# A change to a kernel

A Trainium2 kernel in raw Bass. Each change is traced through the code before it is run; then its result is given, and at the end why.

## The inputs

From the reference program:

~~~python
D_MODEL = 2048
BATCH = 1
SEQ = 256
DEPTH = 1
SGU_WIDTH = D_MODEL // 2
SGU_CHUNK = 128
SGU_GROUPS = 8
SGU_GROUP_DIM = SGU_WIDTH // SGU_GROUPS
HY_WIDTH = D_MODEL // 2
HY_ORDER = 2
HY_SHORT = 3
HY_EMB = 33
HY_BANDS = (HY_EMB - 1) // 2
HY_FILTER_HIDDEN = 64
HY_DIRS = 2
HY_DECAY_TARGET = 1e-2
HY_FAST_DECAY = 0.3
HY_SLOW_DECAY = 1.5
HY_FILTER_INIT_SCALE = 0.05
N_BRANCHES = 2
D_FF = 4 * D_MODEL
IN_WIDTH = 2 * SGU_WIDTH + (HY_ORDER + 1) * HY_WIDTH + N_BRANCHES * D_MODEL
N_MOD = 6
DEEPNORM_ALPHA = (2.0 * DEPTH) ** 0.25
DEEPNORM_BETA = (8.0 * DEPTH) ** -0.25
LN_EPS = 1e-5
DEPTH_2 = 2
PLE_DIM = 256
POOL_EXPAND = 2
E_POOL = POOL_EXPAND * D_MODEL
POOL_WINDOWS = (2, 4, 8, 16)
N_POOL_GROUPS = len(POOL_WINDOWS)
G_POOL = E_POOL // N_POOL_GROUPS
N_HEADS = D_MODEL // 128
Q_RANK = 512
KV_RANK = 512
NOPE_DIM = 128
ROPE_DIM = 64
V_DIM = 128
QK_DIM = NOPE_DIM + ROPE_DIM
E_MLA = N_HEADS * V_DIM
ROPE_THETA = 10000.0
Q_BLOCK = 128
NEG_INF = -1e30
def setup_inputs(seed=0):
    out = dict(first_inputs(seed))
    for name, value in second_inputs(seed + 1).items():
        if name != "x":
            out[name + "_2"] = value
    return out
def setup_inputs(seed=0):
    import zlib
    import numpy as np
    out = dict(_drawn_inputs(seed))
    spreads = {}
    factors = {'b_ada': 4.589,
     'b_in': 8.0,
     'sgu_ln_g': 8.0,
     'sgu_ln_b': 8.0,
     'sgu_b': 8.0,
     'hy_conv_b': 8.0,
     'hy_w1': 5.372,
     'hy_b1': 8.0,
     'hy_w2': 4.528,
     'hy_b2': 8.0,
     'hy_freq': 8.0,
     'hy_w3': 4.513,
     'b_o': 4.278,
     'b_m1': 8.0,
     'b_m2': 3.976,
     'post_norm_2': 2.74,
     'pool_scale_2': 3.306,
     'mla_q_norm_2': 5.577,
     'mla_kv_norm_2': 3.804,
     'ple_norm_2': 23.172}
    for name, (base, spread) in spreads.items():
        noise = np.random.default_rng([zlib.crc32(name.encode()), seed]).standard_normal(out[name].shape)
        drawn = base * np.exp(spread * noise) if base else spread * noise
        out[name] = __import__('jax').numpy.asarray(drawn.astype(out[name].dtype))
    for name, factor in factors.items():
        out[name] = (out[name] * factor).astype(out[name].dtype)
    return out
~~~

## The kernel

This version passes the check below. Parts that the changes do not touch are left out, as marked.

~~~python
from contextlib import ExitStack
import math
import numpy as np
import concourse.bass as bass
from concourse import mybir
from concourse.alu_op_type import AluOpType as ALU
F32 = mybir.dt.float32
F32R = mybir.dt.float32r
I32 = mybir.dt.int32
ACT = mybir.ActivationFunctionType
AX = mybir.AxisListType
ds = bass.ds
P = 128
S = 256
D = 2048
KT = D // P
W1 = D // 2
FF = 4 * D
CH = 512
UNIT = 2048
HALF = UNIT // 2
SLOTS = 4
# ... lines 23 to 26 left out
NOPE, ROPE, VD = 128, 64, 128
# ... lines 28 to 30 left out
HID = 64
# ... lines 32 to 43 left out
    dft = np.stack([cos_tf, -sin_tf, (cos_tf / S).T, (-sin_tf / S).T])
# ... lines 45 to 53 left out
        for to in range(S):
# ... lines 55 to 57 left out
    freq = (10000.0 ** (-np.arange(0, ROPE, 2, dtype=np.float32) / ROPE))[None, :]
# ... lines 59 to 76 left out
        self.first, self.rounds, self.chunks = first, rounds, chunks
# ... lines 78 to 101 left out
    def half(self, i, j):
        return self._line(lambda r: 2 * self.kinds[:self.first + r * self.length + j].count("w"), i)
    def half_slot(self, j, half):
        return (2 * self.kinds[:self.first + j].count("w") + half) % SLOTS
# ... lines 106 to 108 left out
    for name, rounds, chunks in STREAM:
# ... lines 110 to 122 left out
def block_kernel(nc, a, out):
    ctx = ExitStack()
    ST = stages()
    def sem(name):
        return ctx.enter_context(nc.semaphore(name))
    ctx.enter_context(nc.sbuf_tensor("slab", [P, 207 * KB // 4], F32))
    def at(name, kb, shape, dt=F32):
        return nc.alloc_sbuf_tensor_at(name, [P, *shape], dt, offset=16512 + int(kb * KB))
    raw = [at(f"raw{i}", 8 * i, [UNIT]) for i in range(SLOTS)]
    w_hi = [at(f"w_hi{i}", 32 + 4 * i, [HALF], F32R) for i in range(SLOTS)]
    w_lo = [at(f"w_lo{i}", 48 + 4 * i, [HALF], F32R) for i in range(SLOTS)]
# ... lines 134 to 141 stand in the diff
    window = at("window", 140, [2, W1])
    w3 = at("w3", 148, [4 * W1])
# ... lines 144 to 151 left out
    spec_out = [at("spec_out0", 180, [4, CH]), at("spec_out1", 190, [4, CH])]
# ... lines 153 to 173 stand in the diff
    ln_b = at("ln_b", 160, [D])
# ... lines 175 to 212 left out
    y_fm = [at(f"y_fm{i}", 190 + 4 * i, [4, S]) for i in range(2)]
# ... lines 214 to 223 stand in the diff
    ones = at("ones", 204.125, [2])
# ... lines 225 to 233 left out
    freq = at("freq", 189, [ROPE // 2])
# ... lines 235 to 239 left out
    sm_max = at("sm_max", 206.75, [4, 2])
# ... lines 241 to 251 stand in the diff
    lo_split = sem("lo_split")
    first_done = sem("first_done")
    half_used = sem("half_used")
# ... lines 255 to 258 left out
    mod_ready = sem("mod_ready")
    pair_empty = sem("pair_empty")
    wide_empty = sem("wide_empty")
    fm_full = sem("fm_full")
    fm_empty = sem("fm_empty")
    fm_hi = sem("fm_hi")
    fm_lo = sem("fm_lo")
# ... lines 266 to 285 left out
    spec_stored = [sem(f"spec_stored{i}") for i in range(2)]
    bias_full = [sem(f"bias_full{i}") for i in range(2)]
# ... lines 288 to 293 left out
    std_ready = sem("std_ready")
# ... lines 295 to 311 stand in the diff
    hy_gated = sem("hy_gated")
    gate_sig = sem("gate_sig")
    gate_stored = [sem(f"gate_stored{i}") for i in range(2)]
    gate_loaded = [sem(f"gate_loaded{i}") for i in range(2)]
    mix_ready = sem("mix_ready")
    mix_turned = sem("mix_turned")
    x_again = sem("x_again")
# ... lines 319 to 359 left out
    o_ready = sem("o_ready")
# ... lines 361 to 367 stand in the diff
    IN_COLS = ([W1, W1 + CH, 0, CH] + [2 * W1 + W1 * part_n + CH * b for b in range(2) for part_n in range(3)] +
               [5 * W1 + CH * n for n in range(8)])
    def chunk_end(st, i, c):
        pattern = "".join(f + r for f, r in st.chunks[:c + 1])
        return st.half(i, pattern.rindex("w")) + 2
# ... lines 373 to 387 left out
    def _(sync):
        def load(st, i, j, src):
            slot = st.slot(j)
            kind = st.pattern[j]
# ... lines 392 to 399 left out
            dst = raw[slot][:, 0:size]
            if len(src.shape) == 3:
                dst = dst.rearrange("p (k n) -> p k n", k=src.shape[1])
            sync.dma_start(dst, src).then_inc(raw_full[slot], 16)
        def by_chunk(w, q, col, kts=4, width=CH):
# ... lines 405 to 408 left out
        def ada(n, block_n):
# ... lines 410 to 418 stand in the diff
        for i in range(8):
# ... lines 420 to 422 left out
        chunk = 0
        kk = 0
        for name in ("in_vu", "in_h", "in_h2", "in_g"):
            st = ST[name]
            for i in range(st.rounds):
                w = 0
                for j, kind in enumerate(st.pattern):
                    if kind == "a":
                        load(st, i, j, ada(kk % 16, 2 + kk // 16))
# ... lines 432 to 438 stand in the diff
        st = ST["mix"]
        w = b = 0
        for j, kind in enumerate(st.pattern):
# ... lines 442 to 448 left out
        def rows(st, w):
            rounds(sync, st, lambda i: [load(st, i, j, by_row(w, i * st.length + j)) for j in range(st.length)])
        st = ST["w_o"]
# ... lines 452 to 486 left out
        st = ST["pool_g"]
# ... lines 488 to 502 left out
        st = ST["mla_in"]
# ... lines 504 to 520 left out
    def _(pool):
        steps = [0]
        def then(ins):
            steps[0] += 1
            ins.then_inc(g_step, 1)
            pool.wait_ge(g_step, steps[0])
# ... lines 527 to 531 left out
        def start_acc(b):
            buf = acc[ADA_ACC[b]]
            nc.gpsimd.memset(buf[:], 0.0).then_inc(acc_zeroed, 1)
            pool.wait_ge(acc_zeroed, b + 1)
            col = ADA_COLS[b] * D
            pool.dma_start(buf[0:1, :], a["b_ada"][:, col:col + D]).then_inc(acc_ready[ADA_ACC[b]], 16)
# ... lines 538 to 540 left out
        for it in range(4):
# ... lines 542 to 545 left out
            nc.gpsimd.tensor_tensor(h_bwd[:], h_fwd[:], h_bwd[:], ALU.subtract).then_inc(filt_sum, 1)
        pool.wait_ge(spec_mm, 4)
        pool.dma_start(sgu_g[:], a["sgu_ln_g"][0].partition_broadcast(P)).then_inc(sgu_consts, 16)
# ... lines 549 to 626 stand in the diff
            for g in range(2):
# ... lines 628 to 633 stand in the diff
        pool.wait_ge(fm_full, 12)
        pool.wait_ge(mix_ready, 4)
        pool.dma_start(ln_g[:], a["ln1_g"][0].partition_broadcast(P)).then_inc(ln_consts, 16)
        pool.dma_start(ln_b[:], a["ln1_b"][0].partition_broadcast(P)).then_inc(ln_consts, 16)
        def pre_add(bias, gate, ready):
            then(nc.gpsimd.tensor_tensor(bias[:], bias[:], gate[:], ALU.mult))
            for t in range(2):
                then(nc.gpsimd.tensor_scalar(res[:, t], res[:, t], ALPHA, 1.0, ALU.mult, ALU.mult))
                nc.gpsimd.tensor_tensor(res[:, t], res[:, t], bias[:], ALU.add).then_inc(pre_ready, 1)
        pool.wait_ge(mod_ready, 4)
# ... lines 644 to 677 left out
        pool.wait_ge(fm_full, 67)
        pool.dma_start(post_g1[:], a["post_norm_2"][1].partition_broadcast(P)).then_inc(post_in[1], 16)
    @block.tensor
    def _(pe):
        mm = nc.tensor.matmul
        def products(st, i, j, half, kt, hi, lo, banks, first, last, tiles=(0, 1)):
            slot = st.half_slot(j, half)
            pe.wait_ge(lo_split, st.half(i, j) + half + 1)
            for c in range(2):
                wh, wl = (w[slot][:, c * CH:(c + 1) * CH] for w in (w_hi, w_lo))
                k = kt + c if isinstance(kt, int) else kt[0]
# ... lines 689 to 695 stand in the diff
            if 1 in tiles:
                ins.then_inc(half_used, 1)
            elif last and half == 1:
                ins.then_inc(first_done, 1)
        def pair(m):
# ... lines 701 to 707 stand in the diff
            kt = 0
            for kind in "".join(st.chunks[c]):
# ... lines 710 to 715 stand in the diff
            slot = g % 2 if slot is None else slot
            if not isinstance(g, int) or g >= 2:
                pe.wait_ge(fm_empty, g - 1)
            for k in range(4):
                for t in range(2):
                    ins = nc.tensor.transpose(fm_ps[slot][:, k, t * P:(t + 1) * P],
                                              src[:, t, (4 * q + k) * P:(4 * q + k + 1) * P], ident[:])
            ins.then_inc(fm_full, 1)
        def wide_products(st, s, hi, lo, kts, jit=False, kt0=0):
            def body(i):
                j = 0
                for c, kinds in enumerate(st.chunks):
# ... lines 728 to 734 left out
                    for q, tiles in ([(q, (0, 1)) for q in range(whole)] +
                                     [(q, (t,)) for t in range(2) for q in range(whole, len(loads))]):
                        kt = 4 * (c % 2) + q if jit else kt0 + 4 * n + q
# ... lines 738 to 747 left out
        def turn_heads(g, q):
# ... lines 749 to 753 left out
            ins.then_inc(fm_full, 1)
        def ada_sum(b, bank):
            pe.wait_ge(ada_added, 16 * (b + 1))
            for k in range(KT):
                ins = mm(ps[:, bank, k:k + 1], acc[ADA_ACC[b]][:, k * P:(k + 1) * P], ones[:, 0:1],
                         start=True, stop=True)
            ins.then_inc(ada_summed, 1)
# ... lines 761 to 766 stand in the diff
        mm(ps[0:HID, 0, 0:S], w1[0:EMB, :], feats[0:EMB, :], start=True, stop=True).then_inc(hid_mm, 1)
        pe.wait_ge(hid_sin, 1)
        mm(ps[0:HID, 0, 0:S], w2[0:HID, :], hid_arg[0:HID, :], start=True, stop=True).then_inc(hid_mm, 1)
# ... lines 770 to 776 left out
        for it in range(4):
# ... lines 778 to 780 left out
            for d in range(2):
                for t in range(2):
                    col = (2 * d + o) * W1 + c * CH
# ... lines 784 to 807 left out
        def first_chunk(st, groups, kts=KT):
            for g in range(4):
                pe.wait_ge(fm_lo, groups + g + 1)
# ... lines 811 to 814 left out
        st = ST["in_vu"]
        pe.wait_ge(mod_ready, 2)
        first_chunk(st, 0)
        chunk(st, 0, 1, 1, 1, x_hi, x_lo)
        chunk(st, 1, 0, 2, 2, x_hi, x_lo)
        chunk(st, 1, 1, 3, 3, x_hi, x_lo)
# ... lines 821 to 827 stand in the diff
                ins = mm(ps[:, 4 + 2 * t + g // 4, (g % 4) * P:(g % 4 + 1) * P], sgu_wT[:, g],
                         vu[:, 0, t, g * P:(g + 1) * P], start=True, stop=True)
# ... lines 830 to 881 stand in the diff
        pe.wait_ge(mix_ready, 4)
        turn(11, mixed[1], 0)
        pe.wait_ge(pair_empty, 26)
# ... lines 885 to 888 left out
        st = ST["w_o"]
        pe.wait_ge(mod_ready, 4)
        pe.wait_ge(fm_empty, 12)
# ... lines 892 to 897 left out
        st = ST["m1a"]
# ... lines 899 to 925 left out
        st = ST["pool_u"]
# ... lines 927 to 990 left out
        st = ST["mla_in"]
# ... lines 992 to 997 left out
        st = ST["k_pe"]
        pe.wait_ge(pair_empty, 71)
        for half in range(2):
# ... lines 1001 to 1012 left out
        for name, which, kts, m in (("w_uq", 0, 6, 73), ("w_ukv", 1, 8, 79)):
# ... lines 1014 to 1091 left out
    def _(act):
        steps = [0]
        def then(ins):
            steps[0] += 1
            ins.then_inc(s_step, 1)
            act.wait_ge(s_step, steps[0])
        def round_unit(st, i, j):
            for half in range(2):
                h = st.half(i, j) + half
                if half == 0:
                    act.wait_ge(raw_full[st.slot(j)], st.landed(i, j))
                if not isinstance(h, int) or h >= SLOTS:
                    act.wait_ge(half_used, h - (SLOTS - 1))
# ... lines 1105 to 1111 stand in the diff
            for c, (front, rest) in enumerate(st.chunks):
                for n, kind in enumerate(front + rest):
                    if n == len(front):
                        hook(i, c)
                    if kind == "w":
                        round_unit(st, i, j)
# ... lines 1118 to 1123 stand in the diff
            group_read(g, s, read)
            group_round(g, s, hi)
        def group_read(g, s, read):
            y = y_fm[s % 2]
# ... lines 1128 to 1134 stand in the diff
                for k in range(4):
                    ins = read(k, y[:, k], ps_g[:, k])
            ins.then_inc(fm_empty, 1)
        def group_round(g, s, hi):
            act.wait_ge(fm_empty, g + 1)
            nc.scalar.copy(hi, y_fm[s % 2][:]).then_inc(fm_hi, 1)
# ... lines 1141 to 1147 left out
        def rows(name):
            return a[name].rearrange("a (k p) -> (a k) p", p=P)
        vectors = [
            (ident[:], a["k_ident"]), (rows_a[0:64, :], rows("b_m1")), (rows_a[64:96, :], rows("pre_norm_2")),
            (rows_a[96:128, :], rows("ple_norm_2")), (pos_i[0:2, :], rows("positions_2")),
            (rows_b[0:32, :], rows("pool_scale_2")), (rows_b[32:36, :], rows("mla_q_norm_2")),
            (rows_b[36:40, :], rows("mla_kv_norm_2")), (rows_b[40:48, :], a["sgu_b"][0]),
# ... lines 1155 to 1160 stand in the diff
            (freq[:], a["k_freq"][0].partition_broadcast(P)), (w3[0:HID, :], a["hy_w3"][0]),
# ... lines 1162 to 1167 left out
        for dst, src in vectors:
            act.dma_start(dst, src).then_inc(vectors_in, 16)
        for n, (dst, src) in enumerate(matrices):
# ... lines 1171 to 1182 left out
        for it in range(4):
            act.wait_ge(spec_mm, it + 1)
            slot = 1 - it % 2
            if it >= 2:
                act.wait_ge(spec_stored[slot], 16)
            to = spec_out[slot][:].rearrange("p a n -> p (a n)")
# ... lines 1189 to 1191 left out
        def in_vu(i, c):
# ... lines 1193 to 1195 left out
            act.wait_ge(mod_ready, 2)
            act.wait_ge(spec_stored[1], 32)
            for q in range(4):
                group(q, q, x_hi[:, 4 * q:4 * q + 4, :], affine(mod[:, 1], mod[:, 0], q))
        def gelu(n):
            act.wait_ge(pair_empty, n + 1)
            part = vu[:, n // 2, :, (n % 2) * CH:(n % 2 + 1) * CH]
            nc.scalar.activation(part, part, ACT.Gelu).then_inc(gelu_done, 1)
# ... lines 1204 to 1233 stand in the diff
            act.wait_ge(gate_sig, n + 1)
            act.dma_start(gate_dram[:, n * CH:(n + 1) * CH].rearrange("(t p) n -> p t n", p=P), gate_out[n % 2][:]) \
                .then_inc(gate_stored[n % 2], 16)
        def in_g(i, c):
            n = 2 * i + c
# ... lines 1239 to 1259 stand in the diff
        run(ST["mix"], 0, mix_hook)
        st = ST["w_o"]
        run(st, 0, lambda i, c: [group(g, g, x_hi[:, 4 * (g - 8):4 * (g - 7), :], None) for g in (10, 11)]
# ... lines 1263 to 1271 left out
        def root_of_var(n):
            for t in range(2):
# ... lines 1274 to 1276 left out
                nc.scalar.activation(rstd[:, 0, t:t + 1], rstd[:, 0, t:t + 1], ACT.Sqrt, scale=1.0 / D,
                                     bias=eps[:, 1:2]).then_inc(std_ready, 1)
# ... lines 1279 to 1474 left out
    def _(dve):
        steps = [0]
        tt, tsc, stt = nc.vector.tensor_tensor, nc.vector.tensor_scalar, nc.vector.scalar_tensor_tensor
        def then(ins):
            steps[0] += 1
            ins.then_inc(v_step, 1)
            dve.wait_ge(v_step, steps[0])
# ... lines 1482 to 1498 left out
        def run(st, i, hook, ada=None, before=None):
            j = n_a = 0
            if before and isinstance(i, int) and i == 0:
                before()
            for c, (front, rest) in enumerate(st.chunks):
                for n, kind in enumerate(front + rest):
                    if n == len(front):
                        hook(i, c)
                    if kind == "w":
                        rest_unit(st, i, j)
                    else:
                        block_n, kk = ada(i, n_a)
                        add_ada(st, i, j, block_n, kk)
                        n_a += 1
                    j += 1
                if not rest:
                    hook(i, c)
        def no(i, c):
            pass
        def group_rest(s, hi, lo):
            dve.wait_ge(fm_hi, s + 1)
            tt(lo, y_fm[s % 2][:], hi.bitcast(F32), ALU.subtract).then_inc(fm_lo, 1)
        dve.wait_ge(vectors_in, 16 * N_VECTORS)
        nc.vector.tensor_copy(pos_f[0:2, :], pos_i[0:2, :]).then_inc(pos_ready, 1)
# ... lines 1523 to 1528 stand in the diff
        then(tt(cond[:], sig_c[:], fm_b[:, COL["c"]:COL["c"] + KT], ALU.mult))
        def sine_arg(buf, n, k):
            then(tsc(n, buf, INV_2PI, MAGIC, ALU.mult, ALU.add))
# ... lines 1532 to 1535 left out
        def hidden(layer):
            dve.wait_ge(hid_mm, layer + 1)
            bias = fm_b[0:HID, COL["b1"] + layer:COL["b1"] + layer + 1]
            freq = fm_b[0:HID, COL["freq"]:COL["freq"] + 1]
# ... lines 1540 to 1555 left out
        st = ST["ada"]
        for i in range(8):
# ... lines 1558 to 1563 left out
            if i == (1, 3, 4, 5)[3]:
                dve.wait_ge(ada_summed, 1)
# ... lines 1566 to 1572 stand in the diff
            if i or c:
# ... lines 1574 to 1576 left out
            tsc(mod[:, 1], ps[:, 1, 0:KT], 1.0, None, ALU.add).then_inc(mod_ready, 1)
            for q in range(4):
# ... lines 1579 to 1589 stand in the diff
            out_of_pair(ST["in_g"], n // 2, n % 2, 10 + n, gate_out[n % 2][:])
        st = ST["in_vu"]
# ... lines 1592 to 1603 left out
        def sgu_norm2():
# ... lines 1605 to 1607 left out
            for t in range(2):
# ... lines 1609 to 1611 left out
                tt(v, v, sgu_b[:], ALU.add).then_inc(vn_ready, 1)
        def in_h(i, c):
            n = 2 * i + c
# ... lines 1615 to 1621 stand in the diff
                sgu_norm2()
        st = ST["in_h"]
        for i in range(2):
            run(st, i, in_h, lambda i, n: (2, 8 + 4 * i + n))
        def sgu_gate():
            dve.wait_ge(gelu_done, 4)
            for t in range(2):
                dve.wait_ge(sgu_mm, t + 1)
                for g in range(8):
                    u = vu[:, 1, t, g * P:(g + 1) * P]
                    ins = stt(out=u, in0=ps[:, 4 + 2 * t + g // 4, (g % 4) * P:(g % 4 + 1) * P],
# ... lines 1633 to 1639 stand in the diff
        def multiply(n):
# ... lines 1641 to 1665 stand in the diff
                gate_out_(n - 1)
# ... lines 1667 to 1669 left out
                regate(n // 2 - 1)
# ... lines 1671 to 1676 stand in the diff
        st = ST["mix"]
        def mix_out(i, branch):
            n = i % 2
            dve.wait_ge(half_used, chunk_end(ST["mix"], 0, 2 * i + branch))
            banks = ps[:, 2 * branch:2 * branch + 2, :]
            if branch == 0:
                dve.wait_ge(gate_loaded[n], 32 * (i // 2 + 1))
                if i >= 2:
                    dve.wait_ge(fm_full, 8 + i - 1)
                tt(mixed[n][:], banks, gate_in[n][:, 0], ALU.mult).then_inc(pair_empty, 1)
            else:
                tt(mix_b[:], banks, gate_in[n][:, 1], ALU.mult).then_inc(pair_empty, 1)
                dve.wait_ge(pair_empty, 18 + 2 * i + 2)
                tt(mixed[n][:], mixed[n][:], mix_b[:], ALU.add).then_inc(mix_ready, 1)
        def mix_hook(_, n):
            i, c = n // 2, n % 2
# ... lines 1693 to 1701 stand in the diff
                mix_out(i - 1, 1)
                if i >= 2:
                    group_rest(8 + i - 2, x_hi[:, 4 * (i - 2):4 * (i - 1), :], x_lo[:, 4 * (i - 2):4 * (i - 1), :])
# ... lines 1705 to 1729 left out
        def copy_pair(st, i, c, slot, to, free=None):
# ... lines 1731 to 1736 left out
        st = ST["w_o"]
# ... lines 1738 to 2006 left out
~~~

## The check

Each version is built for the chip and then run in the instruction-level simulator with its race detector on. The run must end, and the outputs must be finite and agree with the reference within bounds. A version can fail by a data race, a semaphore race, a deadlock, NaN or inf, wrong values, a read of memory that it has not written, or a refusal by the build. The simulator fills memory that was never written with NaN and refuses most reads of bytes that still belong to an earlier tile.

## Change 1, to the kernel above

~~~diff
--- before.py
+++ after.py
@@ -134,8 +134,8 @@
     res = at("res", 64, [2, D])
     x_hi = at("x_hi", 80, [KT, S], F32R)
     x_lo = at("x_lo", 96, [KT, S], F32R)
-    ya_hi = at("ya_hi", 64, [W1 // P, S], F32R)
-    ya_lo = at("ya_lo", 72, [W1 // P, S], F32R)
+    ya_hi = at("ya_hi", 148, [W1 // P, S], F32R)
+    ya_lo = at("ya_lo", 156, [W1 // P, S], F32R)
     acc = [at("ada_acc0", 112, [D]), at("ada_acc1", 120, [D])]
     dft = at("dft", 128, [4, 2, S])
     sgu_wT = at("sgu_wT", 136, [8, P])
@@ -153,21 +153,16 @@
     vu = at("vu", 140, [2, 2, W1])
     sgu_g = at("sgu_g", 156, [W1])
     sgu_b = at("sgu_b", 160, [W1])
-    zh_out = [at(f"zh_out{i}", 164 + 4 * i, [2, CH]) for i in range(2)]
-    shift = [at(f"shift{i}", 64 + 8 * i, [2, 2, CH]) for i in range(2)]
-    conv_w = at("conv_w", 172, [4, CH])
+    z_fm = [at(f"z_fm{i}", 176 + 4 * i, [4, S]) for i in range(2)]
+    hy = [at(f"hy{i}", 64 + 100 * i, [3, 4, S]) for i in range(2)]
+    hy_r = [at(f"hy_r{i}", 64 + 100 * i, [3, 4, S], F32R) for i in range(2)]
+    hy_tm = at("hy_tm", 76, [2, CH])
     spec = at("spec", 136, [4, CH])
-    prod = at("prod", 144, [4, CH])
-    part = at("part", 152, [2, CH])
-    hy_v = [at(f"hy_v{i}", 156 + 12 * i, [2, CH]) for i in range(2)]
-    hy_x = [at(f"hy_x{i}", 160 + 4 * i, [2, CH]) for i in range(2)]
-    yb_hi = at("yb_hi", 172, [W1 // P, S], F32R)
-    yb_lo = at("yb_lo", 180, [W1 // P, S], F32R)
-    gate_out = [at(f"gate_out{i}", 180 + 4 * i, [2, CH]) for i in range(2)]
-    skip = at("skip", 188, [CH])
-    gate_in = [at(f"gate_in{i}", 136 + 8 * i, [2, 2, CH]) for i in range(2)]
-    mixed = [at(f"mixed{i}", 152 + 4 * i, [2, CH]) for i in range(2)]
-    mix_b = at("mix_b", 160, [2, CH])
+    prod_re = at("prod_re", 144, [2, CH])
+    gate_out = [at("gate_out0", 184, [2, CH]), at("gate_out1", 176, [2, CH])]
+    gate_in = [at("gate_in0", 136, [2, 2, CH]), at("gate_in1", 180, [2, 2, CH])]
+    mixed = [at("mixed0", 144, [2, CH]), at("mixed1", 164, [2, CH])]
+    mix_b = at("mix_b", 76, [2, CH])
     normed = at("normed", 136, [2, D])
     bias_o = at("bias_o", 128, [D])
     ln_g = at("ln_g", 152, [D])
@@ -214,10 +209,12 @@
     sgu_raw = at("sgu_raw", 190, [8, P])
     rows_a = at("rows_a", 194, [P])
     rows_b = at("rows_b", 194.5, [P])
+    rows_c = at("rows_c", 195, [P])
     bias_bc = [at(f"bias_bc{i}", 198 + 2 * i, [CH]) for i in range(2)]
     ident = at("ident", 202, [P])
     fm_a = at("fm_a", 202.5, [P])
     fm_b = at("fm_b", 203, [P])
+    fm_c = at("fm_c", 189.5, [120])
     mod = at("mod", 203.5, [6, KT])
     cond = at("cond", 204, [KT])
     sig_c = at("sig_c", 204.0625, [KT])
@@ -241,11 +238,11 @@
     sm_sum = at("sm_sum", 206.78125, [4, 2])
     sm_inv = at("sm_inv", 206.8125, [4, 2])
     ss = at("ss", 206.84375, [2, 2])
-    COL = dict(pool_scale=0, q_norm=32, kv_norm=36, sgu_b=40, c=48, ln1_g=64, ln1_b=80, b1=96, b2=97, freq=98)
+    COL = dict(pool_scale=0, q_norm=32, kv_norm=36, sgu_b=40, c=48, ln1_g=64, ln1_b=80, b1=96, b2=97, freq=98, skip=100)
+    CONV = dict(z=0, w=24, b=96)
     ps = ctx.enter_context(nc.psum_tensor("ps", [P, 8, CH], F32))
     fm_ps = [ps[:, 4 + 2 * g:6 + 2 * g, :].rearrange("p a (b s) -> p (a b) s", s=S) for g in range(2)]
     spec_dram = nc.dram_tensor("spec_dram", [2, 2, P, 4 * CH], F32).ap()
-    conv_dram = nc.dram_tensor("conv_dram", [6, P, 2 * CH], F32).ap()
     gate_dram = nc.dram_tensor("gate_dram", [S, 2 * D], F32).ap()
     raw_full = [sem(f"raw_full{i}") for i in range(SLOTS)]
     hi_split = sem("hi_split")
@@ -295,17 +292,11 @@
     vn_ready = sem("vn_ready")
     sgu_mm = sem("sgu_mm")
     sgu_out = sem("sgu_out")
-    shifted = [sem(f"shifted{i}") for i in range(2)]
-    edges_set = sem("edges_set")
-    row_set = sem("row_set")
-    conv_read = sem("conv_read")
+    z_fm_ready = sem("z_fm_ready")
     conv_done = sem("conv_done")
-    conv_w_in = sem("conv_w_in")
-    conv_stored = sem("conv_stored")
-    hy_v_in = sem("hy_v_in")
-    hy_x_in = [sem(f"hy_x_in{i}") for i in range(2)]
+    tm_full = sem("tm_full")
+    tm_ready = sem("tm_ready")
     spec_in = sem("spec_in")
-    skip_in = sem("skip_in")
     hy_f = sem("hy_f")
     hy_prod = sem("hy_prod")
     hy_i = sem("hy_i")
@@ -361,7 +352,7 @@
     out_stored = sem("out_stored")
     RES_END = 10
     block = ctx.enter_context(nc.Block())
-    N_VECTORS = 15
+    N_VECTORS = 19
     ADA_COLS = [0, 1, 3, 2, 4, 5]
     ADA_ACC = [0, 1, 1, 0, 1, 0]
     ADA_NTH = [1, 1, 2, 2, 3, 3]
@@ -410,9 +401,9 @@
             col = ADA_COLS[block_n] * D
             return w_ada[:, ds(n, 1), col:col + D]
         def load_bias(n, col):
-            slot = n % 2 if isinstance(n, int) else None
+            slot = n % 2
             if n >= 2:
-                sync.wait_ge(pair_empty, n - 1)
+                sync.wait_ge(pair_empty, min(n - 1, 3) if n <= 11 else n - 1)
             sync.dma_start(bias_bc[slot][:], a["b_in"][0, col:col + CH].partition_broadcast(P)) \
                 .then_inc(bias_full[slot], 16)
         st = ST["ada"]
@@ -432,7 +423,7 @@
                         kk += 1
                         continue
                     load(st, i, j, by_chunk(w_in, w % 4, IN_COLS[chunk]))
-                    if w % 4 == 2:
+                    if w % 4 == 2 and name in ("in_vu", "in_g"):
                         load_bias(chunk, IN_COLS[chunk])
                     w += 1
                     chunk += w % 4 == 0
@@ -549,78 +540,30 @@
         pool.dma_start(sgu_b[:], a["sgu_ln_b"][0].partition_broadcast(P)).then_inc(sgu_consts, 16)
         pool.wait_ge(mod_ready, 2)
         start_acc(2)
-        def load_conv_w(n):
-            col = IN_COLS[4 + n] - 2 * W1
-            pool.dma_start(conv_w[:, 0:3], a["hy_conv_w"][0, :, col:col + CH].partition_broadcast(P)) \
-                .then_inc(conv_w_in, 16)
-            pool.dma_start(conv_w[:, 3], a["hy_conv_b"][0, col:col + CH].partition_broadcast(P)) \
-                .then_inc(conv_w_in, 16)
-        def load_block(n, dst, done):
-            pool.dma_start(dst.rearrange("p t n -> p (t n)"), conv_dram[n]).then_inc(done, 16)
+        start_acc(3)
         def load_spec(n):
             b, o = n // 2, n % 2
-            for slot in range(2 if n == 0 else 0):
-                pool.wait_ge(spec_stored[slot], 32)
             pool.dma_start(spec[:].rearrange("p a n -> p (a n)"), spec_dram[o, b]).then_inc(spec_in, 16)
-        def load_skip(n):
-            b, o = n // 2, n % 2
-            pool.dma_start(skip[:], a["hy_skip"][0, o, b * CH:(b + 1) * CH].partition_broadcast(P)) \
-                .then_inc(skip_in, 16)
-        pool.wait_ge(fm_full, 4)
-        for i in range(2):
-            nc.gpsimd.memset(shift[i][96:P, 1, 1], 0.0).then_inc(edges_set, 1)
-        load_conv_w(0)
-        for n in range(6):
-            if n == 1:
-                start_acc(3)
-            if n == 3:
-                pool.wait_ge(vn_ready, 2)
-                pool.wait_ge(conv_stored, 32)
-                load_block(0, hy_v[0][:], hy_v_in)
-                load_block(1, hy_x[0][:], hy_x_in[0])
-            if n == 4:
-                pool.wait_ge(fm_full, 6)
-                load_spec(0)
-                load_skip(0)
-            pool.wait_ge(conv_w_in, 32 * (n + 1))
-            pool.wait_ge(shifted[n % 2], 64 * (n // 2 + 1))
-            now, before, after = zh_out[n % 2][:], shift[n % 2][:, 0], shift[n % 2][:, 1]
-            nc.gpsimd.memset(shift[n % 2][0:1, 0, 0], 0.0).then_inc(row_set, 1)
-            pool.wait_ge(row_set, n + 1)
-            w = [conv_w[:, j:j + 1, :].to_broadcast([P, 2, CH]) for j in range(4)]
-            nc.gpsimd.tensor_tensor(before, before, w[0], ALU.mult)
-            nc.gpsimd.tensor_tensor(after, after, w[2], ALU.mult)
-            then(nc.gpsimd.tensor_tensor(now, now, w[1], ALU.mult))
-            nc.gpsimd.tensor_tensor(before, before, now, ALU.add).then_inc(conv_read, 1)
-            pool.wait_ge(conv_read, n + 1)
-            then(nc.gpsimd.tensor_tensor(before, before, after, ALU.add))
-            nc.gpsimd.tensor_tensor(before, before, w[3], ALU.add).then_inc(conv_done, 1)
-            pool.wait_ge(conv_done, n + 1)
-            pool.dma_start(conv_dram[n].rearrange("p (t n) -> p t n", t=2), before).then_inc(conv_stored, 16)
-            if n < 5:
-                load_conv_w(n + 1)
-            if n == 4:
-                pool.wait_ge(conv_stored, 64)
-                load_block(2, hy_x[1][:], hy_x_in[1])
-        load_block(3, hy_v[1][:], hy_v_in)
+        for slot in range(2):
+            pool.wait_ge(spec_stored[slot], 32)
+        pool.wait_ge(fm_full, 6)
+        load_spec(0)
         pool.wait_ge(mod_ready, 3)
         start_acc(4)
-        for n in range(1, 4):
-            pool.wait_ge(hy_prod, n)
-            load_spec(n)
-            pool.wait_ge(hy_gated, n)
-            load_skip(n)
-            if n == 1:
-                pool.wait_ge(conv_stored, 96)
-                load_block(4, hy_x[0][:], hy_x_in[0])
-            if n == 2:
-                load_block(5, hy_x[1][:], hy_x_in[1])
+        pool.wait_ge(hy_i, 1)
+        load_spec(1)
+        pool.wait_ge(fm_full, 7)
+        load_spec(2)
+        pool.wait_ge(hy_i, 2)
+        load_spec(3)
         for i in range(4):
             if i >= 2:
                 pool.wait_ge(mix_ready, i - 1)
             if i < 2:
-                pool.wait_ge(hy_prod if i == 0 else hy_gated, 4)
+                pool.wait_ge(fm_full, 8)
                 pool.wait_ge(gate_stored[i], 48)
+                if i:
+                    pool.wait_ge(gate_stored[0], 64)
             if i == 2:
                 for g in range(2):
                     pool.wait_ge(gate_stored[g], 64)
@@ -628,6 +571,7 @@
                 pool.dma_start(gate_in[i % 2][:, g],
                                gate_dram[:, g * D + i * CH:g * D + (i + 1) * CH].rearrange("(t p) n -> p t n", p=P)) \
                     .then_inc(gate_loaded[i % 2], 16)
+        pool.wait_ge(hy_gated, 4)
         pool.dma_start(bias_o[:], a["b_o"][0].partition_broadcast(P)).then_inc(bias_o_in, 16)
         pool.wait_ge(half_used, end(ST["mix"]))
         pool.dma_start(res[:], a["x"][0].rearrange("(t p) n -> p t n", p=P)).then_inc(x_again, 16)
@@ -689,7 +633,8 @@
                 start, stop = (first and c == 0, last and c == 1) if isinstance(kt, int) else (first, last)
                 for t in tiles:
                     bank = banks(c, t)
-                    xh, xl = (x[:, k, t * P:(t + 1) * P] for x in (hi, lo))
+                    xh, xl = (x(k)[:, t * P:(t + 1) * P] if callable(x) else x[:, k, t * P:(t + 1) * P]
+                              for x in (hi, lo))
                     mm(bank, xh, wl, start=start, stop=False)
                     mm(bank, xh, wh, start=False, stop=False)
                     ins = mm(bank, xl, wh, start=False, stop=stop)
@@ -701,7 +646,7 @@
             return lambda c, t: ps[:, 2 * m + t, :]
         def wide(half):
             return lambda c, t: ps[:, 4 * t + 2 * half + c, :]
-        def chunk(st, i, c, m, m_static, hi, lo, kts=KT):
+        def chunk(st, i, c, m, m_static, hi, lo, kts=KT, middle=None):
             j = sum(len(f + r) for f, r in st.chunks[:c])
             if not isinstance(m, int) or m >= 2:
                 pe.wait_ge(pair_empty, m - 1)
@@ -710,6 +655,30 @@
                 if kind == "w":
                     for half in range(2):
                         products(st, i, j, half, kt, hi, lo, pair(m_static % 2), kt == 0, kt + 2 == kts)
+                        kt += 2
+                    if middle and kt == KT // 2:
+                        middle()
+                j += 1
+        def chunk_fm(st, i, c, m):
+            j = sum(len(f + r) for f, r in st.chunks[:c])
+            pe.wait_ge(pair_empty, m - 1)
+            kt = 0
+            for kind in "".join(st.chunks[c]):
+                if kind == "w":
+                    for half in range(2):
+                        slot = st.half_slot(j, half)
+                        pe.wait_ge(lo_split, st.half(i, j) + half + 1)
+                        for e in range(2):
+                            k = kt + e
+                            for ct in range(4):
+                                wh, wl = (w[slot][:, e * CH + ct * P:e * CH + (ct + 1) * P] for w in (w_hi, w_lo))
+                                to = ps[:, 2 * (m % 2) + ct // 2, ct % 2 * S:(ct % 2 + 1) * S]
+                                mm(to, wl, x_hi[:, k, :], start=k == 0 and ct % 2 == 0, stop=False,
+                                   skip_group_check=True)
+                                mm(to, wh, x_hi[:, k, :], start=False, stop=False, skip_group_check=True)
+                                ins = mm(to, wh, x_lo[:, k, :], start=False, stop=k == KT - 1,
+                                         skip_group_check=True)
+                        ins.then_inc(half_used, 1)
                         kt += 2
                 j += 1
         def turn(g, src, q, slot=None):
@@ -761,6 +730,7 @@
         pe.wait_ge(vectors_in, 16 * N_VECTORS)
         nc.tensor.transpose(ps[:, 4, 0:P], rows_a[:], ident[:])
         nc.tensor.transpose(ps[:, 4, P:2 * P], rows_b[:], ident[:])
+        nc.tensor.transpose(ps[:, 4, 3 * P:3 * P + 120], rows_c[0:120, :], ident[0:120, 0:120])
         pe.wait_ge(pos_ready, 1)
         nc.tensor.transpose(ps[:, 4, 2 * P:2 * P + 2], pos_f[0:2, :], ident[0:2, 0:2]).then_inc(setup_tr, 1)
         pe.wait_ge(hidden_in, 64)
@@ -821,7 +791,7 @@
         st = ST["in_h"]
         for i in range(2):
             for c in range(2):
-                chunk(st, i, c, 4 + 2 * i + c, c, x_hi, x_lo)
+                chunk_fm(st, i, c, 4 + 2 * i + c)
         pe.wait_ge(vn_ready, 2)
         for t in range(2):
             for g in range(8):
@@ -830,52 +800,62 @@
             ins.then_inc(sgu_mm, 1)
         st = ST["in_h2"]
         for c in range(2):
-            chunk(st, 0, c, 8 + c, c, x_hi, x_lo)
+            chunk_fm(st, 0, c, 8 + c)
         pe.wait_ge(sgu_out, 1)
         turn(4, vu[:, 1], 0)
         turn(5, vu[:, 1], 1)
         pe.wait_ge(fm_empty, 5)
         ada_sum(2, 4)
-        def forward(n):
+        def turn_signal(n):
             b, o = n // 2, n % 2
             if n == 0:
-                pe.wait_ge(mod_ready, 3)
                 pe.wait_ge(fm_empty, 6)
+            if o == 0:
+                pe.wait_ge(conv_done, 3 * b + 1)
             else:
                 pe.wait_ge(hy_gated, n)
-            if o == 0:
-                pe.wait_ge(hy_v_in, 16 * (b + 1))
+            for t in range(2):
+                for ct in range(4):
+                    ins = nc.tensor.transpose(ps[:, 6 + t, ct * P:(ct + 1) * P], hy[b][:, 0, ct, t * P:(t + 1) * P],
+                                              ident[:])
+            ins.then_inc(tm_full, 1)
+        def forward(n):
+            pe.wait_ge(tm_ready, n + 1)
+            if n == 0:
+                pe.wait_ge(mod_ready, 3)
+            else:
+                pe.wait_ge(hy_gated, n)
             for m in range(2):
                 for f in range(2):
                     for t in range(2):
-                        ins = mm(ps[:, 4 + 2 * m + f, :], dft[:, m, t, f * P:(f + 1) * P], hy_v[b][:, t, :],
+                        ins = mm(ps[:, 4 + 2 * m + f, :], dft[:, m, t, f * P:(f + 1) * P], hy_tm[:, t, :],
                                  start=t == 0, stop=t == 1)
             ins.then_inc(hy_f, 1)
         def inverse(n):
             pe.wait_ge(hy_prod, n + 1)
-            for t in range(2):
-                for m in range(2):
+            for ct in range(4):
+                for m, part in enumerate((prod_re[:], spec[:, 2:4])):
                     for f in range(2):
-                        ins = mm(ps[:, 4 + t, :], dft[:, 2 + m, f, t * P:(t + 1) * P], prod[:, 2 * m + f, :],
-                                 start=m + f == 0, stop=m + f == 2)
-            ins.then_inc(hy_i, 1)
+                        ins = mm(ps[:, 4 + ct // 2, ct % 2 * S:(ct % 2 + 1) * S], part[:, f, ct * P:(ct + 1) * P],
+                                 dft[:, 2 + m, f, :], start=m + f == 0, stop=m + f == 2)
+            ins.then_inc(fm_full if n % 2 else hy_i, 1)
         st = ST["in_g"]
         for n in range(8):
-            chunk(st, n // 2, n % 2, 10 + n, n, x_hi, x_lo)
+            chunk(st, n // 2, n % 2, 10 + n, n, x_hi, x_lo,
+                  middle=(lambda n=n: turn_signal(n // 2)) if n % 2 == 0 else None)
             if n % 2 == 0:
                 forward(n // 2)
             else:
                 inverse(n // 2)
-        turn(6, hy_v[0], 0, slot=1)
+        def yb(part):
+            return lambda k: hy_r[k // 4][:, part, k % 4, :]
         st = ST["mix"]
         pe.wait_ge(fm_lo, 6)
         for i in range(4):
             chunk(st, 0, 2 * i, i * 2 + 18, 0, ya_hi, ya_lo, W1 // P)
             if i == 0:
-                pe.wait_ge(hy_gated, 4)
-                turn(7, hy_v[1], 0, slot=0)
                 pe.wait_ge(fm_lo, 8)
-            chunk(st, 0, 2 * i + 1, i * 2 + 19, 1, yb_hi, yb_lo, W1 // P)
+            chunk(st, 0, 2 * i + 1, i * 2 + 19, 1, yb(1), yb(2), W1 // P)
             if i:
                 pe.wait_ge(mix_ready, i)
                 turn(8 + i - 1, mixed[(i - 1) % 2], 0)
@@ -1105,7 +1085,7 @@
                 n = st.size // 2
                 nc.scalar.copy(w_hi[st.half_slot(j, half)][:, 0:n], raw[st.slot(j)][:, half * n:(half + 1) * n]) \
                     .then_inc(hi_split, 1)
-        def run(st, i, hook, before=None):
+        def run(st, i, hook, before=None, tail=None):
             j = 0
             if before and isinstance(i, int) and i == 0:
                 before()
@@ -1118,6 +1098,8 @@
                     j += 1
                 if not rest:
                     hook(i, c)
+                if tail:
+                    tail(i, c)
         def no(i, c):
             pass
         def group(g, s, hi, read):
@@ -1128,7 +1110,7 @@
             act.wait_ge(fm_full, g + 1)
             if s >= 2:
                 act.wait_ge(fm_lo, s - 1)
-            ps_g = fm_ps[1 - g % 2 if g in (6, 7) else g % 2]
+            ps_g = fm_ps[g % 2]
             if read is None:
                 ins = nc.scalar.copy(y[:], ps_g)
             else:
@@ -1155,6 +1137,10 @@
             (rows_b[48:64, :], rows("c")), (rows_b[64:80, :], rows("ln1_g")), (rows_b[80:96, :], rows("ln1_b")),
             (rows_b[96:97, 0:HID], a["hy_b1"]), (rows_b[97:98, 0:HID], a["hy_b2"]),
             (rows_b[98:99, 0:HID], a["hy_freq"]),
+            (rows_b[100:116, :], a["hy_skip"][0].rearrange("o (k p) -> (o k) p", p=P)),
+            (rows_c[0:24, :], rows("b_in")[2 * W1 // P:5 * W1 // P]),
+            (rows_c[24:96, :], a["hy_conv_w"][0].rearrange("j (k p) -> (j k) p", p=P)),
+            (rows_c[96:120, :], rows("hy_conv_b")),
         ]
         matrices = [
             (feats[0:EMB, :], a["k_feats"]), (w1[0:EMB, :], a["hy_w1"][0]), (w2[0:HID, :], a["hy_w2"][0]),
@@ -1204,30 +1190,40 @@
         st = ST["in_vu"]
         for i in range(2):
             run(st, i, in_vu)
-        def shift_tokens(n):
-            act.wait_ge(pair_empty, 4 + n + 1)
+        def conv_column(name, n, ct, tap=0):
+            col = CONV[name] + 24 * tap + n % 3 * (W1 // P) + n // 3 * 4 + ct
+            return fm_c[:, col:col + 1]
+        def conv_center(n):
+            act.wait_ge(half_used, chunk_end(ST["in_h"], n // 2, n % 2) if n < 4 else chunk_end(ST["in_h2"], 0, n - 4))
+            act.wait_ge(pair_empty, 4 + n)
+            if n >= 2:
+                act.wait_ge(conv_done, n - 1)
             if n == 0:
-                act.wait_ge(edges_set, 2)
-            if n >= 2:
-                act.wait_ge(conv_stored, 16 * (n - 1))
-            z, to, done = zh_out[n % 2], shift[n % 2], shifted[n % 2]
-            act.dma_start(to[1:P, 0], z[0:P - 1]).then_inc(done, 16)
-            act.dma_start(to[0:1, 0, 1], z[P - 1:P, 0]).then_inc(done, 16)
-            act.dma_start(to[0:P - 1, 1], z[1:P]).then_inc(done, 16)
-            act.dma_start(to[P - 1:P, 1, 0], z[0:1, 1]).then_inc(done, 16)
+                act.wait_ge(fm_full, 4)
+                act.wait_ge(spec_stored[0], 32)
+            z = z_fm[n % 2]
+            for ct in range(4):
+                ins = nc.scalar.activation(z[:, ct], ps[:, 2 * (n % 2) + ct // 2, ct % 2 * S:(ct % 2 + 1) * S],
+                                           ACT.Identity, bias=conv_column("z", n, ct))
+            ins.then_inc(pair_empty, 1)
+            act.wait_ge(pair_empty, 5 + n)
+            for ct in range(4):
+                ins = nc.scalar.activation(hy[n // 3][:, n % 3, ct], z[:, ct], ACT.Identity,
+                                           scale=conv_column("w", n, ct, 1), bias=conv_column("b", n, ct))
+            ins.then_inc(z_fm_ready, 1)
         def sgu_std(i, c):
             n = 2 * i + c
             if n == 0:
                 gelu(3)
             else:
-                shift_tokens(n - 1)
+                conv_center(n - 1)
             if n == 2:
                 act.wait_ge(var_ready, 1)
                 nc.scalar.activation(rstd[:, 0], rstd[:, 0], ACT.Sqrt).then_inc(std_ready, 1)
         st = ST["in_h"]
         for i in range(2):
             run(st, i, sgu_std)
-        run(ST["in_h2"], 0, lambda i, c: shift_tokens(3 + c))
+        run(ST["in_h2"], 0, lambda i, c: conv_center(3 + c))
         def gate(n):
             act.wait_ge(pair_empty, 10 + n + 1)
             nc.scalar.activation(gate_out[n % 2][:], gate_out[n % 2][:], ACT.Sigmoid).then_inc(gate_sig, 1)
@@ -1239,21 +1235,28 @@
             if n == 0:
                 for q in range(2):
                     group_read(4 + q, 4 + q, None)
-                shift_tokens(5)
+                conv_center(5)
             else:
                 gate(n - 1)
             if n == 3:
-                act.wait_ge(conv_stored, 96)
                 for q in range(2):
                     group_round(4 + q, 4 + q, ya_hi[:, 4 * q:4 * q + 4, :])
+            if n == 5:
+                yb_round(0)
+        def signal_copy(n):
+            act.wait_ge(tm_full, n + 1)
+            nc.scalar.copy(hy_tm[:], ps[:, 6:8, :]).then_inc(tm_ready, 1)
+        def yb_round(b):
+            act.wait_ge(hy_gated, 2 * b + 2)
+            nc.scalar.copy(hy_r[b][:, 1], hy[b][:, 0]).then_inc(fm_hi, 1)
         st = ST["in_g"]
         for i in range(4):
-            run(st, i, in_g)
+            run(st, i, in_g, tail=lambda i, c: signal_copy(i) if c == 0 else None)
         def mix_hook(_, c):
             if c == 0:
                 gate(7)
-            if c < 2:
-                group(6 + c, 6 + c, yb_hi[:, 4 * c:4 * c + 4, :], None)
+            if c == 0:
+                yb_round(1)
             elif c % 2 == 0 and c >= 4:
                 i = c // 2 - 2
                 group(8 + i, 8 + i, x_hi[:, 4 * i:4 * i + 4, :], None)
@@ -1523,6 +1526,7 @@
         dve.wait_ge(setup_tr, 1)
         then(nc.vector.tensor_copy(pos[:], ps[:, 4, 2 * P:2 * P + 2]))
         nc.vector.tensor_copy(fm_a[:], ps[:, 4, 0:P])
+        nc.vector.tensor_copy(fm_c[:], ps[:, 4, 3 * P:3 * P + 120])
         nc.vector.tensor_copy(fm_b[:], ps[:, 4, P:2 * P]).then_inc(vectors_out, 1)
         dve.wait_ge(vectors_out, 1)
         dve.wait_ge(c_sig, 1)
@@ -1566,7 +1570,9 @@
                 nc.vector.tensor_copy(mod[:, 0], ps[:, 6, 0:KT]).then_inc(mod_ready, 1)
         def out_of_pair(st, i, c, m, out_):
             dve.wait_ge(half_used, chunk_end(st, i, c))
-            dve.wait_ge(bias_full[m % 2], 16 * (m // 2 + 1))
+            if m == 10:
+                dve.wait_ge(pair_empty, 10)
+            dve.wait_ge(bias_full[m % 2], 16 * ((m if m < 4 else m - 6) // 2 + 1))
             bias = bias_bc[m % 2][:].unsqueeze(1).to_broadcast([P, 2, CH])
             tt(out_, ps[:, 2 * (m % 2):2 * (m % 2) + 2, :], bias, ALU.add).then_inc(pair_empty, 1)
         def in_vu(i, c):
@@ -1579,11 +1585,19 @@
                 group_rest(q, x_hi[:, 4 * q:4 * q + 4, :], x_lo[:, 4 * q:4 * q + 4, :])
         def vu_out(m):
             out_of_pair(ST["in_vu"], m // 2, m % 2, m, vu[:, m // 2, :, (m % 2) * CH:(m % 2 + 1) * CH])
-        def zh_out_(n):
-            st, i = (ST["in_h"], n // 2) if n < 4 else (ST["in_h2"], 0)
-            if n >= 2:
-                dve.wait_ge(conv_read, n - 1)
-            out_of_pair(st, i, n % 2, 4 + n, zh_out[n % 2][:])
+        def conv_sides(n):
+            dve.wait_ge(z_fm_ready, n + 1)
+            z, to = z_fm[n % 2], hy[n // 3]
+            col = n % 3 * (W1 // P) + n // 3 * 4
+            for tap in (0, 2):
+                for ct in range(4):
+                    o, i = to[:, n % 3, ct], z[:, ct]
+                    o, i = (o[:, 1:S], i[:, 0:S - 1]) if tap == 0 else (o[:, 0:S - 1], i[:, 1:S])
+                    w = CONV["w"] + 24 * tap + col + ct
+                    ins = stt(out=o, in0=i, scalar=fm_c[:, w:w + 1], in1=o, op0=ALU.mult, op1=ALU.add)
+                if tap == 0:
+                    then(ins)
+            ins.then_inc(conv_done, 1)
         def gate_out_(n):
             if n >= 2:
                 dve.wait_ge(gate_stored[n % 2], 16 * (n // 2))
@@ -1615,7 +1629,7 @@
             if n == 0:
                 vu_out(3)
             else:
-                zh_out_(n - 1)
+                conv_sides(n - 1)
             if n == 1:
                 sgu_norm()
             if n == 3:
@@ -1633,7 +1647,7 @@
                               scalar=fm_b[:, COL["sgu_b"] + g:COL["sgu_b"] + g + 1], in1=u, op0=ALU.add, op1=ALU.mult)
             ins.then_inc(sgu_out, 1)
         def in_h2(i, c):
-            zh_out_(3 + c)
+            conv_sides(3 + c)
             if c == 0:
                 sgu_gate()
         run(ST["in_h2"], 0, in_h2)
@@ -1641,25 +1655,37 @@
             dve.wait_ge(hy_f, n + 1)
             dve.wait_ge(spec_in, 16 * (n + 1))
             re, im = ps[:, 4:6, :], ps[:, 6:8, :]
-            k_re, k_im, o_re, o_im = spec[:, 0:2], spec[:, 2:4], prod[:, 0:2], prod[:, 2:4]
-            tt(o_re, re, k_re, ALU.mult)
-            then(tt(part[:], im, k_im, ALU.mult))
-            then(tt(o_re, o_re, part[:], ALU.subtract))
-            tt(o_im, re, k_im, ALU.mult)
-            then(tt(part[:], im, k_re, ALU.mult))
-            tt(o_im, o_im, part[:], ALU.add).then_inc(hy_prod, 1)
+            k_re, k_im = spec[:, 0:2], spec[:, 2:4]
+            tt(prod_re[:], re, k_re, ALU.mult)
+            then(tt(hy_tm[:], im, k_im, ALU.mult))
+            tt(prod_re[:], prod_re[:], hy_tm[:], ALU.subtract)
+            then(tt(k_im, re, k_im, ALU.mult))
+            then(tt(hy_tm[:], im, k_re, ALU.mult))
+            tt(k_im, k_im, hy_tm[:], ALU.add).then_inc(hy_prod, 1)
         def regate(n):
-            dve.wait_ge(hy_i, n + 1)
-            dve.wait_ge(skip_in, 16 * (n + 1))
-            dve.wait_ge(hy_x_in[n % 2], 16 * (n // 2 + 1))
-            y = hy_v[n // 2][:]
-            then(tt(y, y, skip[:].unsqueeze(1).to_broadcast([P, 2, CH]), ALU.mult))
-            then(tt(y, y, ps[:, 4:6, :], ALU.add))
-            tt(y, y, hy_x[n % 2][:], ALU.mult).then_inc(hy_gated, 1)
+            b, o = n // 2, n % 2
+            if o:
+                dve.wait_ge(fm_full, 7 + b)
+            else:
+                dve.wait_ge(hy_i, b + 1)
+                dve.wait_ge(conv_done, 3 * b + 3)
+            for ct in range(4):
+                y, col = hy[b][:, 0, ct], COL["skip"] + 8 * o + 4 * b + ct
+                ins = stt(out=y, in0=y, scalar=fm_b[:, col:col + 1], in1=ps[:, 4 + ct // 2, ct % 2 * S:(ct % 2 + 1) * S],
+                          op0=ALU.mult, op1=ALU.add)
+            if o:
+                ins.then_inc(fm_empty, 1)
+                dve.wait_ge(fm_empty, 7 + b)
+            else:
+                then(ins)
+            tt(hy[b][:, 0], hy[b][:, 0], hy[b][:, 1 + o], ALU.mult).then_inc(hy_gated, 1)
+        def yb_rest(b):
+            dve.wait_ge(fm_hi, 7 + b)
+            tt(hy_r[b][:, 2], hy[b][:, 0], hy_r[b][:, 1].bitcast(F32), ALU.subtract).then_inc(fm_lo, 1)
         def in_g(i, c):
             n = 2 * i + c
             if n == 0:
-                zh_out_(5)
+                conv_sides(5)
                 dve.wait_ge(ada_summed, 3)
                 nc.vector.tensor_copy(mod[:, 2], ps[:, 4, 0:KT]).then_inc(mod_ready, 1)
             else:
@@ -1671,6 +1697,8 @@
             if n == 3:
                 for q in range(2):
                     group_rest(4 + q, ya_hi[:, 4 * q:4 * q + 4, :], ya_lo[:, 4 * q:4 * q + 4, :])
+            if n == 5:
+                yb_rest(0)
         st = ST["in_g"]
         for i in range(4):
             run(st, i, in_g, lambda i, n: (3, 4 * i + n))
@@ -1693,9 +1721,7 @@
             if n == 0:
                 gate_out_(7)
                 regate(3)
-            if n < 2:
-                dve.wait_ge(gate_stored[n], 64)
-                group_rest(6 + n, yb_hi[:, 4 * n:4 * n + 4, :], yb_lo[:, 4 * n:4 * n + 4, :])
+                yb_rest(1)
             if c == 1:
                 mix_out(i, 0)
             elif i:
~~~

### Trace

1. The diff, hunk by hunk.
- ya_hi/ya_lo move to 148-156 and 156-164 KiB.
- New z_fm (176, 180), hy/hy_r (64-76, 164-176), hy_tm (76-80), prod_re (144-148). gate_out, gate_in, mixed and mix_b (76-80) move.
- New rows_c (195) and fm_c (189.5), table CONV, and skip=100 added to COL; conv_dram goes.
- Semaphores: z_fm_ready, tm_full and tm_ready replace shifted, conv_stored and others. N_VECTORS 15 to 19.
- Sync: biases only for in_vu and in_g, with a new wait count.
- Pool: the convolution is removed; spec loads and the gate_in waits change; hy_gated 4 is placed before bias_o.
- PE: callable operands, `middle`, chunk_fm, rows_c transpose, turn_signal, forward, inverse; mix reads yb(1), yb(2).
- ACT: `tail`, four vectors, conv_center, signal_copy, yb_round.
- DVE: fm_c copy, out_of_pair counts, conv_sides, multiply, regate, yb_rest.

2. Setup. The added DMAs number four: skip, b_in, conv_w, conv_b, so 19 agrees. rows_c rows 0:24, 24:96 and 96:120 are all written. Its transpose goes to bank 4 columns 384:504, inside 512 and clear of pos at 256:258. `fm_c` is copied before the copy that increments vectors_out. Column 24+24*tap+8*(n%3)+4*(n//3)+ct has its maximum at tap 2, n=5, ct=3: 24+48+16+4+3=95, just below b=96. Skip ends at 100+8+4+3=115, as loaded. The tenants of 188-190 in left-out lines cannot be checked.

3. Biases. Is the count right with six chunks missing? Slot 0 receives n=0, 2, 10; m=10 waits 16*((10-6)//2+1)=48, its third load. m=11 gives 48 too. The reload n=11 waits pair_empty 3, while slot 1's last reader, m=3, makes it 4. That wait alone is one short. However, Sync's in_g weight loads reuse raw slots whose lo_split comes from DVE work placed after vu_out(3), though the wait in `load` is left out. This is a weak place, not a shown fault.

4. pair_empty now has two incrementing engines. Counts 1-4 come from DVE. ACT waits `pair_empty, 4 + n` before its increment for n=0..5, giving 5..10; DVE at m=10 waits 10 first. The order of increments is closed.

5. chunk_fm. Bank 2*(m%2)+ct//2, columns ct%2*256. start only for k=0, ct even. For ct=1 the PSUM page of the Trainium skill says a matmul without the first flag overwrites where bits are clear; ct=0 has just cleared the bank, so ct=1 overwrites and later accumulates. m=4 waits pair_empty 3, freeing banks 0-1 of m=2; m=9 waits 8. Correct sums.

6. Convolution. conv_center(n) waits half_used at the chunk end and, for n>=2, conv_done n-1, which is conv_sides(n-2), the last reader of z_fm[n%2]. It waits its own pair_empty before reading z, and z_fm_ready precedes the DVE taps. Tap 0 adds z[t-1] into 1:S, tap 2 adds z[t+1] into 0:S-1, with `then` between. For n=0, fm_full 4 and spec_stored[0] 32 cover the old tenants of 64-80 and 180-188. Parts n%3 = 0,1,2 match IN_COLS.

7. Does `middle` deadlock? At n=0 PE stops with four halves used. ACT reaches its hook after local half 3 and increments fm_empty to 6; its last half of the chunk, local 7, waits for base+4, already met. The tail signal_copy(0) then gives tm_ready 1 for forward(0). At n=2 hy_gated 1 needs regate(0), hy_i 1 and inverse(0) after chunk 1, all earlier. At n=6 hy_gated 3 needs inverse(2) after chunk 5. No cycle appears in the printed lines; the branch conditions in 1665-1671 are partly left out.

8. Spectral product. hy_tm receives im*k_im; the subtraction reads it; `then` on re*k_im follows before hy_tm is rewritten. The earlier read of k_im was completed by `then`. inverse contracts f with part as stationary operand and dft[:, 2+m, f, :] as moving, giving channels by tokens in banks 4-5. A later group's start in the bank clears bits only, and the earlier group has ended, so its data stays.

9. fm_full goes to 7 and 8 by inverse(1) and inverse(3). fm_empty goes to 7 and 8 by regate; ACT's 9 follows turn(8), which waited mix_ready 1, a DVE increment after regate(3). fm_hi and fm_lo reach 8 through yb_round and yb_rest. yb_round waits hy_gated 2b+2, so both x parts have been consumed before overwriting.

10. Reused space in mix. gate_in0 (136-144) waits fm_full 8, after inverse(3) read spec. gate_in1 (180-188) also waits gate_stored[0] 64, so gate_out0 is free. mixed1 (164-168) covers hy[1] part 0, last read by DVE in yb_rest(1) and by ACT before fm_hi 8. ln_g and ln_b wait fm_full 12 and mix_ready 4.

11. mix_b at 76-80 remains. `res = at("res", 64, [2, D])` is 2*2048*4 = 16 KiB, 64 to 80, so mix_b is its last 4 KiB, token tile 1, columns 1024-2047. Who orders the reload of res? Pool runs `pool.wait_ge(half_used, end(ST["mix"]))` and then `pool.dma_start(res[:], ...)`. The waits on fm_full 12 and mix_ready 4 come only after that DMA. Pool's earlier mix_ready wait is i-1 = 2 at i=3.

12. DVE in mix_out(3, 1): `dve.wait_ge(half_used, chunk_end(ST["mix"], 0, 7))`, the last chunk, then `tt(mix_b[:], banks, gate_in[n][:, 1], ALU.mult)`, then pair_empty 18+6+2=26, then the add that reads mix_b and increments mix_ready to 4. Both sides are released by the final half_used of mix. No edge leads from the DVE write or read of mix_b to the DMA, nor the reverse. half_used did suffice for PE-only readers such as the old ya_hi/ya_lo at 64-80, and suffices for hy_r[0]; it does not cover a DVE scratch filled after those products. Could another wait close it? Pool's added hy_gated 4 precedes mix_out(0, 0), and the gate_loaded increments point the other way. Nothing closes it.

13. Weighing. The DMA write of res and DVE's write and read of mix_b in the fourth mix group are unordered on every schedule, so a race detector should report it. Overwriting would also spoil mixed[1] or the residual, but the race is met first. The bias reload in step 3 is weaker. The forecast is a data race on 76-80 KiB.

Verdict before the run: it fails with a data race (chance of passing: 6 in 100).

### Result

The version failed with a data race.

~~~text
RaceCondition: Single-core race (core 0)
WRITE(mix_b_100) without proper synchronization with prior op WRITE(res_61) that updates x_again to 16, but this WRITE only waited on x_again >= 0. The prior op is SDMA packets on SWDGE queue 0 (qPoolDynamic) engines 0,1,2,3,4,5,6,7,8,9,10,11,12,13,14,15 (#21 on engine 0).
Prior Instruction I-1980 :  PL DMACopy wait:S[half_used]>=176 out=[dt.float32@res_61_set:[[4096, 128], [2048, 2], [1, 2048]]] in=[dt.float32@in_x_set:[[2048, 128], [262144, 2], [1, 2048]]] queue=qPoolDynamic mode=Copy oob_is_err=True cce_op=AluOpType.bypass single_packet=False ant_dge_precooked=False  update:S[x_again]+=16
Current Instruction I-16816 : DVE TensorTensor wait:S[half_used]>=176 out=[dt.float32@mix_b_100_set:[[1024, 128], [1, 1024]]] in=[dt.float32@ps_set+1024:[[4096, 128], [1, 1024]], dt.float32@gate_in1_97_set+1024:[[2048, 128], [1, 1024]]] op=AluOpType.mult  update:S[pair_empty]++1
~~~

## Trying a fix

Steps 11 and 12 found it: the reload `WRITE(res_61)` and DVE's `WRITE(mix_b_100)` both wait only on `half_used` 176. The new `mix_b` at 76 set it off. Pool must wait for `mix_ready` 4, DVE's last use of `mix_b`, before that DMA; moving scratch is unnecessary.

~~~diff
--- before.py
+++ after.py
@@ -575,4 +575,5 @@
         pool.dma_start(bias_o[:], a["b_o"][0].partition_broadcast(P)).then_inc(bias_o_in, 16)
         pool.wait_ge(half_used, end(ST["mix"]))
+        pool.wait_ge(mix_ready, 4)
         pool.dma_start(res[:], a["x"][0].rearrange("(t p) n -> p t n", p=P)).then_inc(x_again, 16)
         pool.wait_ge(fm_full, 12)
~~~

The add that raises `mix_ready` to 4 is DVE's last read of `mix_b`, so the DMA now follows every access there; `half_used` still covers PE's reads of `hy_r[0]`. No cycle arises: all four `gate_in` loads are issued earlier, and Pool already waits for the same count after the DMA. The remaining risk is a later tenant in left-out lines that the moved buffers now meet, hidden until now. Chance of passing: 83 in 100.

The patched version passed the check.

The run confirms that ordering the `res` reload after `mix_ready` 4 removes the reported race, and no other fault shows in the simulator; the patched version was not run on a chip. The patch cures the fault and keeps the new `mix_b` place. It gives up the overlap of that reload with whatever DVE still has to do up to the last add of mix. The same wait further down is now redundant.

## Why change 1 failed

A destination may be rewritten only after the last access to its old contents on the engine that makes it, and a count that merely starts that engine is no such proof. Before the change `mix_b` stood at 160, where the load of `ln_b` already waited for `mix_ready` 4. The space 64-80 then held `ya_hi` and `ya_lo`, whose last readers were matmuls counted by `half_used`.

On a chip the DMA and DVE run independently; the Trainium skill's overview calls unsynchronised access to the same memory a real hazard. Loaded x could replace the product, or the product could spoil the residual. How often timing would expose it is not run.

The trace in hindsight. The trace's forecast was right, and steps 11 and 12 decided it.

Step 3 was left open: `pair_empty, min(n - 1, 3)` gives 3 for n=11, one short of m=3's release, with cover only through raw-slot reuse whose wait is left out. The patched version keeps that line and passes, so the simulator does not object; the chip question is not run. Step 2 left the tenants of 188-190 unseen, and step 7 could not see part of the DVE branch conditions. The pass settles both for the simulator only.

To carry over. When a scratch buffer is moved under a later DMA destination, check that the waits before the DMA, directly or through a chain of other waits, cover the scratch's last writer and reader on their own engine; a matmul count that released the former PE-read tenants does not cover DVE work started by that same count.
